# A change to a kernel

A Trainium2 kernel in raw Bass. Each change is traced through the code before it is run; then its result is given, and at the end why.

## The inputs

From the reference program:

~~~python
D_MODEL = 1024
BATCH = 1
SEQ = 512
DEPTH = 1
HEAD_DIM = 64
NSA_HEADS = 8
NSA_KV_GROUPS = 2
SWA_HEADS = 8
SWA_KV_GROUPS = 2
FOX_HEADS = 8
MIX_WIDTH = 8 * HEAD_DIM
N_BRANCH = 3
Q_BLOCK = 128
CMP_LEN = 32
CMP_STRIDE = 16
CMP_HIDDEN = 256
SLC_LEN = 64
SLC_TOPK = 8
NSA_WINDOW = 256
SWA_WINDOW = 128
N_BUCKETS = 32
MAX_DISTANCE = 128
D_FF = 256 * ((8 * D_MODEL // 3 + 255) // 256)
CONV_WIDTH = 3
RMS_EPS = 1e-6
NEG_INF = -1e30
FORCE_SCORE = 1e9
N_QK_GAINS = 6
KV_A = NSA_KV_GROUPS * HEAD_DIM
KV_B = SWA_KV_GROUPS * HEAD_DIM
IN_SPLITS = (
    ('a_q', NSA_HEADS * HEAD_DIM), ('a_kc', KV_A), ('a_vc', KV_A), ('a_ks', KV_A), ('a_vs', KV_A),
    ('a_kw', KV_A), ('a_vw', KV_A), ('a_gate', NSA_HEADS * 3),
    ('b_q', SWA_HEADS * HEAD_DIM), ('b_k', KV_B), ('b_v', KV_B),
    ('c_q', FOX_HEADS * HEAD_DIM), ('c_k', FOX_HEADS * HEAD_DIM), ('c_v', FOX_HEADS * HEAD_DIM),
    ('c_f', FOX_HEADS),
    ('merge', N_BRANCH * D_MODEL),
)
DEPTH_2 = 2
def setup_inputs(seed=0):
    out = dict(first_inputs(seed))
    for name, value in second_inputs(seed + 1).items():
        if name != "x":
            out[name + "_2"] = value
    return out
def setup_inputs(seed=0):
    import zlib
    import numpy as np
    out = dict(_drawn_inputs(seed))
    spreads = {}
    factors = {'qk_gain': 2.922,
     'sinks': 7.727,
     'conv_b': 3.78,
     'b_ada_2': 2.752,
     'q_scale_2': 8.0,
     'k_scale_2': 8.0,
     'sgu_ln_g_2': 25.069,
     'sgu_ln_b_2': 25.059,
     'b_spatial_2': 25.528,
     'w_branch_a_2': 3.224}
    for name, (base, spread) in spreads.items():
        noise = np.random.default_rng([zlib.crc32(name.encode()), seed]).standard_normal(out[name].shape)
        drawn = base * np.exp(spread * noise) if base else spread * noise
        out[name] = jnp.asarray(drawn.astype(out[name].dtype))
    for name, factor in factors.items():
        out[name] = (out[name] * factor).astype(out[name].dtype)
    return out
~~~

## The kernel

This version passes the check below. Parts that the changes do not touch are left out, as marked.

~~~python
from contextlib import ExitStack
import numpy as np
import concourse.bass as bass
from concourse import mybir
F32 = mybir.dt.float32
R32 = mybir.dt.float32r
ACT = mybir.ActivationFunctionType
ALU = mybir.AluOpType
AX = mybir.AxisListType
P = 128
T = 512
TT = T // P
D = 1024
DK = D // P
HD = 64
# ... lines 16 to 21 left out
N_CMP = 31
CMP_HID = 256
L_TAB = 384
LAYERS = 2
ADA = 12
ADA_MERGE = 11
ADA_A, ADA_C, ADA_D = 3, 2, 3
ADA_B = ADA_A * 3 * DK
# ... lines 30 to 36 stand in the diff
SELECT_2 = AT_SELECT + 5 * P
NORM_W = AT_SELECT + MAX_NORMED * P
C_AQ, C_KC, C_KS, C_VS, C_KW, C_VW, C_GATE = 0, 512, 768, 896, 1024, 1152, 1280
C_BQ, C_BK, C_BV = 1304, 1816, 1944
C_CQ, C_CK, C_CV, C_CF, C_MERGE = 2072, 2584, 3096, 3608, 3616
def shape_constants():
    p = np.arange(P)[:, None]
    c = np.arange(P)[None, :]
    ident = np.eye(P, dtype=np.float32)
    block = ((p // HD) == (c // HD)).astype(np.float32)
# ... lines 47 to 70 left out
    angle = np.concatenate([angle, angle], axis=0)
    swap = np.zeros((P, P), np.float32)
    even = np.arange(0, P, 2)
    swap[even + 1, even] = -1
    swap[even, even + 1] = 1
    rope = np.concatenate([np.cos(angle), np.sin(angle), swap], axis=1).astype(np.float32)
    index = np.arange(P, dtype=np.float32)[:, None]
    before = (np.arange(P)[:, None] < np.arange(P)[None, :]).astype(np.float32)
    count = np.broadcast_to(np.arange((T // P + 1) * P, dtype=np.float32), (P, (T // P + 1) * P))
# ... lines 80 to 87 stand in the diff
    for first in (0, 32):
        norm[np.arange(P), AT_ONES + first + side] = 1
        for i in range(MAX_NORMED):
            norm[first + 2 * i + side, AT_SELECT + i * P + np.arange(P)] = 1
    return {"cst_norm": norm, "cst_lists": lists, "cst_square": square, "cst_buckets": np.concatenate(rows, axis=1), "cst_rope": rope}
IDENT, BLOCK, WIN, CAUSAL, SEEN, FOXSEL = 0, 128, 256, 384, 896, 897
CST_W = 897 + H
LATE_W = 32 + LAYERS * SMALL
# ... lines 96 to 101 left out
        return np.concatenate([a.T, a.T], axis=0)
# ... lines 103 to 110 left out
def gating_weights(given):
    return np.ascontiguousarray(given["w_spatial_2"].transpose(0, 3, 1, 2))
def gating_shifts(given):
# ... lines 114 to 117 left out
    return np.concatenate(parts, axis=3)
# ... lines 119 to 127 left out
class Program:
    def __init__(self, nc, dram):
        self.nc, self.dram, self.stages = nc, dram, 0
        self.retired = []
    def sb(self, ctx, name, shape, dtype=F32):
        return ctx.enter_context(self.nc.sbuf_tensor(f"{name}_{self.stages}", shape, dtype))
    def ps(self, ctx, name, shape):
        return ctx.enter_context(self.nc.psum_tensor(f"{name}_{self.stages}", shape, F32))
    def stage(self, *names, drains=True):
        return Stage(self, names, drains)
# ... lines 138 to 158 left out
class Stage:
    def __init__(self, prog, names, drains):
        self.prog, self.names, self.drains = prog, names, drains
    def __enter__(self):
        prog = self.prog
        prog.stages += 1
        self.holder, self.sems = prog.semaphores(self.names)
        self.block = prog.nc.Block(no_gpsimd_drain=not self.drains)
        return self.block.__enter__(), dict(zip(self.names, self.sems))
    def __exit__(self, *exc):
        prog, block = self.prog, self.block
# ... lines 170 to 208 left out
class Split:
# ... lines 210 to 224 left out
    def rest(self, dve, s, i):
# ... lines 226 to 228 left out
        dve.tensor_tensor(lo, view, hi.bitcast(F32), ALU.subtract).then_inc(s["lo_ready"], 1)
        if leaves:
            dve.wait_ge(s["lo_ready"], i + 1)
            dve.sem_inc(self.ring.used, 1)
# ... lines 233 to 240 left out
class Modulation:
    def __init__(self, prog, ctx, cond, first, end, buffers):
        self.buffers = buffers
        self.prog, self.cond, self.first, self.end = prog, cond, first, end
# ... lines 245 to 286 left out
    def finish(self, prog, mod, small):
        cols = slice(4 * self.first, 4 * self.end)
        with prog.stage("biased") as (block, s):
# ... lines 290 to 293 left out
            def _(dve):
                dve.wait_ge(self.summed, self.end - self.first)
                dve.tensor_tensor(mod[:, cols], self.bank[:, :], small[:, cols], ALU.add).then_inc(s["biased"], 1)
# ... lines 297 to 310 left out
        self.normed, self.turned = normed, turned
# ... lines 312 to 314 left out
        for n, (j, x, gain) in enumerate(normed):
# ... lines 316 to 324 left out
def project_heads(prog, ring, tiles, h, end, normed, turned, tables=(), forget=None, sinks=None):
# ... lines 326 to 328 left out
    with ExitStack() as ctx:
# ... lines 330 to 334 left out
        turn_ps = prog.ps(ctx, "turned", [P, T])
# ... lines 336 to 349 left out
        with side as (block, s):
            @block.sync
            def _(sp):
# ... lines 353 to 356 left out
                if sinks is not None:
                    sp.dma_start(sinks[:, 0, :], d["sinks"].to_broadcast([P, H])).then_inc(s["sinks_loaded"], 16)
# ... lines 359 to 370 left out
            def _(pe):
# ... lines 372 to 389 left out
                def turn(v):
# ... lines 391 to 413 left out
            def _(act):
# ... lines 415 to 419 left out
                def square(n):
                    j, x, gain = normed[n]
# ... lines 422 to 461 left out
            def _(dve):
# ... lines 463 to 473 left out
                def scale(n):
                    j, x, gain = normed[n]
# ... lines 476 to 502 left out
        self.prog, self.tables, self.group, self.order = prog, tables, group, order
        self.width = tables.shape[2]
        self.first = 2 + (H + 2) * order
        self.count = count
# ... lines 507 to 568 left out
class Forget:
    SEMS = ("bias_loaded", "logs_ready", "rows_clear", "rows_step")
    def __init__(self, prog, ctx, f, left, right):
        self.prog, self.f, self.left, self.right = prog, f, left, right
# ... lines 573 to 595 left out
    def rows(self, dve, s, step):
        work, left, right, minus, prog = self.work, self.left, self.right, self.minus, self.prog
# ... lines 598 to 609 left out
        elif step in (3, 4):
            base = HD * (step - 3)
# ... lines 612 to 615 left out
        elif 5 <= step < 5 + H:
            h = step - 5
            base = HD * (h % 2)
# ... lines 619 to 624 left out
def attention(prog, units, oT, loads=()):
    nc = prog.nc
    with ExitStack() as ctx:
        scores = prog.ps(ctx, "scores", [P, 4, T])
        turned = prog.ps(ctx, "turned", [P, 2, T])
# ... lines 630 to 636 left out
        with prog.stage("scores_ready", "logits_ready", "probs_ready", "scaled", "turned_ready", "probsT_ready",
# ... lines 638 to 647 left out
            def _(pe):
# ... lines 649 to 657 left out
                def turn(u):
# ... lines 659 to 741 left out
                        dve.tensor_scalar(probs, probs, a, x["factor"], ALU.mult, ALU.mult).then_inc(s["scaled"], 1)
# ... lines 743 to 779 left out
    for which in range(2):
# ... lines 781 to 793 left out
    for part in range(2):
# ... lines 795 to 800 left out
def opening(prog, ring, params, x_tok, square, gather, xT, x_loaded, gain, heads_gains, query_scales, cond, h):
    nc, d = prog.nc, prog.dram
    hi, lo = h
    with ExitStack() as ctx:
        x_hat = prog.sb(ctx, "x_hat", [P, TT, D])
        select = prog.sb(ctx, "select_whole", [N_ROWS, NORM_W - AT_SELECT])
# ... lines 807 to 810 left out
        banks = prog.ps(ctx, "turned", [P, DK, T])
# ... lines 812 to 904 left out
            prog.select = prog.sb(heads, "select", [N_ROWS, NORM_W - AT_SELECT], R32)
            prog.zeros = prog.sb(heads, "zeros", [P, T])
# ... lines 907 to 946 left out
def mixer_a(prog, ring, at, h, oT, gains, pos, tables_b):
    nc, d = prog.nc, prog.dram
    with ExitStack() as ctx:
# ... lines 950 to 968 left out
        turned = [(5, *by_token(vT[:, 1, :], w_tok[:, :, 0:P]), False),
                  (6, *by_token(vT[:, 2, :], w_tok[:, :, P:P + 3 * H]), True),
                  (8, *by_token(vT[:, 0, :], v_tok[:, :, :]), False)]
# ... lines 972 to 976 left out
        for m in range(H // 2):
            for t in range(TT):
                tile = (m, slice(t * P, (t + 1) * P))
                for branch in range(3):
                    for h in (2 * m, 2 * m + 1):
# ... lines 982 to 998 left out
                        else:
                            n = 7 + 8 * t
                            first = 415 - P * t
                            units.append(unit(query, kcT[side, g, 0:n], n, [(n, vc[0:n, g, :])], tile,
                                              bias=tables[:, h, first:first + 16 * (n - 1) + 1:16],
                                              factor=factors[:, h:h + 1] if t == 0 else gate, **ends))
        attention(prog, units, oT[:, 0, :, :])
def compress(prog, ring, at, cT, kcT, vc, pos, gain, tables, near, w_tok, factors):
    nc, d = prog.nc, prog.dram
    with ExitStack() as ctx:
        w2 = prog.sb(ctx, "w2", [P, 2, 2, HD])
        window = prog.sb(ctx, "window", [P, 2, 16, 2 * N_CMP])
        hid = prog.sb(ctx, "hid", [P, 2, 2, 2 * N_CMP])
        hid_rows = prog.sb(ctx, "hid_rows", [2 * N_CMP, 2, CMP_HID])
        made = prog.ps(ctx, "hidden", [P, 2, T])
        turned = prog.ps(ctx, "hidden_turned", [P, 2, T])
# ... lines 1015 to 1126 left out
        turned = [(5, *by_token(vT[:, 0, :], v_tok[:, :, :]), False)]
# ... lines 1128 to 1158 left out
        turned = [(9 + i, *by_token(vT[:, i, :], v_tok[:, :, i * P:(i + 1) * P]), False) for i in range(4)]
# ... lines 1160 to 1173 left out
def merge_branches(prog, ring, c0, h, oT, y, n_branch, ada=None):
# ... lines 1175 to 1289 left out
def residual_product(prog, ring, c0, y, xT, factor=None, ada=None, x_loaded=None, norm=None):
    nc = prog.nc
    with ExitStack() as ctx:
# ... lines 1293 to 1298 left out
        if norm:
            squares, gain, sums, h_hi, h_lo = norm
# ... lines 1301 to 1581 left out
EXPERTS, TOP, GROUPS, TOP_GROUPS = 64, 8, 8, 4
FF = 256
ROUTED_SCALE = 2.5
EXPERT = 3 * DK * FF
SEATS = P // 2
# ... lines 1587 to 1620 left out
        self.mem = prog.sb(ctx, "experts", [P, 5, EXPERT])
# ... lines 1622 to 1637 left out
        for part in range(3):
# ... lines 1639 to 1648 left out
class Passes:
# ... lines 1650 to 1654 left out
        self.note = prog.sb(ctx, "note", [P, P, 3])
# ... lines 1656 to 1658 left out
        self.gathered, self.scattered = sems[0:2], sems[2:4]
    def parts(self, b):
        return (ALL,) if b == 0 else self.halves
    def select(self, prog, dve, b, es, firsts, seat, info):
        if b == 1:
            for i, e in enumerate(es):
                dve.tensor_copy(self.picked[:, :, i:i + 1, :], info[:, :, bass.ds(e, 1), :])
        for t in range(TT):
            for i, e in enumerate(es):
                part = self.parts(b)[i]
                last = dve.tensor_scalar(self.seats[:, b, t, part], prog.count[:, 0:part.stop - part.start], firsts[i],
                                         seat[:, t, bass.ds(e, 1)], ALU.add, ALU.is_equal)
        return last
# ... lines 1672 to 1682 left out
        for i, part in enumerate(self.parts(b)):
# ... lines 1684 to 1686 left out
        for i, part in enumerate(self.parts(b)):
# ... lines 1688 to 1690 left out
    def gather(self, prog, pool, b, last_token):
        return pool.indirect_dma_start(self.x[:, b, :], None, prog.dram["tokens"],
                                       bass.IndirectOffsetOnAxis(ap=self.read_at[:, b:b + 1], axis=0),
                                       bounds_check=last_token, oob_is_err=False)
# ... lines 1695 to 1698 left out
def token_inputs(prog, ring, at, l, xT, mod, h, qk, tables, qT, kT, v_tok, zT, uT, v):
# ... lines 1700 to 1702 left out
    with ExitStack() as ctx:
# ... lines 1704 to 1709 left out
        select = prog.sb(ctx, "select_whole", [N_ROWS, SELECT_2 - AT_SELECT])
# ... lines 1711 to 1715 left out
        turned = prog.ps(ctx, "turned", [P, 2, T])
# ... lines 1717 to 1736 left out
        with prog.stage(*Split.SEMS, "gather_loaded", "gather_ready", "select_ready", "rope_loaded", "tables", "affine_loaded", "h_made", "h_rounded", "h_split", "emptied_dve",
# ... lines 1738 to 1741 left out
            def _(sp):
                ring.run_ahead(sp, 0)
                sp.dma_start(gather[:, :], d["cst_norm"][:, 0:AT_SELECT]).then_inc(s["gather_loaded"], 16)
                sp.dma_start(select[:, :], d["cst_norm"][0:N_ROWS, AT_SELECT:SELECT_2]).then_inc(s["gather_loaded"], 16)
                sp.dma_start(rope[:, :], d["cst_rope"]).then_inc(s["rope_loaded"], 16)
                for i, name in enumerate(("sgu_ln_g_2", "sgu_ln_b_2")):
                    sp.dma_start(affine[:, i, :], d[name][l:l + 1, :].to_broadcast([P, SGU])).then_inc(s["affine_loaded"], 16)
# ... lines 1749 to 1754 left out
            def _(pool):
# ... lines 1756 to 1758 left out
                pool.tensor_copy(prog.select[:, :], select[:, :]).then_inc(s["select_ready"], 1)
# ... lines 1760 to 1880 left out
            def _(dve):
                def make_h(k):
                    if k >= 2:
                        dve.wait_ge(s["h_split"], k - 1)
                    dve.tensor_scalar(whole[:, k % 2, :], xT[:, k, :], mod[:, SCALE1 + k:SCALE1 + k + 1],
                                      mod[:, SHIFT1 + k:SHIFT1 + k + 1], ALU.mult, ALU.add).then_inc(s["h_made"], 1)
                def rest_of_h(k):
                    dve.wait_ge(s["h_rounded"], k + 1)
                    dve.tensor_tensor(h_lo[:, k, :], whole[:, k % 2, :], h_hi[:, k, :].bitcast(F32),
                                      ALU.subtract).then_inc(s["h_split"], 1)
# ... lines 1891 to 1894 left out
                def rest_of_square(n):
# ... lines 1896 to 1898 left out
                    dve.tensor_tensor(sq_lo[:, n % 2, :], sq[:, :], sq_hi[:, n % 2, :].bitcast(F32),
                                      ALU.subtract).then_inc(s["sq_split"], 1)
# ... lines 1901 to 1935 left out
                for i in range(1, 28):
# ... lines 1937 to 1951 left out
                    if i == 18:
                        dve.wait_ge(s["rstd_rounded"], 1)
                        dve.tensor_tensor(rstd[32:n_rows, :], root[32:n_rows, :], rstd[32:n_rows, :].bitcast(F32),
                                          ALU.subtract).then_inc(s["rstd_split"], 1)
# ... lines 1956 to 2005 left out
def route_tokens(prog, experts, passes, late_norms, mod, xT, rw, rb, shared_down, shared_down_loaded,
                 hid, sel, seat, info, plan, base):
    nc, d = prog.nc, prog.dram
    gain, shift = late_norms[:, 0, :], late_norms[:, 1, :]
    with ExitStack() as ctx:
# ... lines 2011 to 2028 left out
        over = prog.sb(ctx, "over", [P, EXPERTS, 8])
        halves, wholes, odd, odd_from, last_seat = [
            prog.sb(ctx, name, [P, EXPERTS]) for name in ("halves", "wholes", "odd", "odd_from", "last_seat")]
        to = prog.sb(ctx, "units_to", [P, 2, EXPERTS])
        less = prog.sb(ctx, "less", [P, 2, 32])
        more = prog.sb(ctx, "more", [P, 2, 2, EXPERTS])
        fewer = prog.sb(ctx, "fewer", [P, 2, EXPERTS])
        x4 = prog.sb(ctx, "x4", [P, 2, 2])
        found = prog.sb(ctx, "found", [P, 2, 2, 2])
# ... lines 2038 to 2044 stand in the diff
        turned_ps = banks[:, 3, 0:TT * EXPERTS].rearrange("p (t e) -> p t e", t=TT)
        scoreT = prog.sb(ctx, "score_turned", [EXPERTS, T])
        count_ps = banks[:, 2, 0:EXPERTS]
        place_ps = banks[:, 3, 0:TT * EXPERTS].rearrange("p (t e) -> p t e", t=TT)
        plan_ps = banks[:, 0, :].rearrange("p (i n) -> p i n", i=4)
        shared_ps = [[banks[:, 6 - 2 * m + j, :] for m in range(2)] for j in range(2)]
        with prog.stage("shared_loaded", "folded", "rows_turned", "stats_ready", "moments_ready", "root_ready", "rstd_ready",
# ... lines 2052 to 2054 left out
                        "read_noted", "go", drains=False) as (block, s):
# ... lines 2056 to 2060 left out
            def _(pool):
                pool.memset(passes.x[:, :, :], 0.0).then_inc(s["cleared"], 1)
                last_token = pool.to_reg(T - 1)
                pool.wait_ge(s["cleared"], 1)
                pool.wait_ge(s["stored"], 16)
                for b in range(2):
                    pool.wait_ge(s["read_noted"], b + 1)
                    pool.sem_inc(s["go"], 1)
                    passes.gather(prog, pool, b, last_token).then_inc(passes.gathered[b], 16)
            @block.sync
            def _(sp):
                for j in range(2):
                    sp.dma_start(shared_up[:, j, :, :], rows(experts.shared[j])).then_inc(s["shared_loaded"], 16)
                sp.dma_start(shared_down[:, :, :], rows(experts.shared[2], 2)).then_inc(shared_down_loaded, 16)
# ... lines 2075 to 2080 left out
            def _(pe):
# ... lines 2082 to 2120 left out
                def find_first():
                    pe.wait_ge(s["plan_ready"], 1)
                    e = experts_of(pe, 0)[0]
                    pe.wait_ge(s["matched"], 1)
                    passes.find(pe, 0, e, info, find_ps[0]).then_inc(s["found"], 1)
                def find_second():
                    pe.wait_ge(s["matched"], 2)
                    passes.find(pe, 1, None, info, find_ps[1]).then_inc(s["found"], 1)
# ... lines 2129 to 2163 left out
                pe.wait_ge(s["shared_loaded"], 32)
# ... lines 2165 to 2169 left out
            def _(act):
# ... lines 2171 to 2177 left out
                for k in range(DK):
                    act.wait_ge(s["back_made"], k + 1)
                    act.activation(xT[:, k, :], banks[:, k % 2, :], ACT.Identity, bias=shift[:, k:k + 1],
                                   scale=gain[:, k:k + 1]).then_inc(s["x_made"], 1)
# ... lines 2182 to 2194 left out
            def _(dve):
# ... lines 2196 to 2202 left out
                def shared_hidden(m):
                    dve.wait_ge(s["silu_ready"], m + 1)
                    dve.wait_ge(s["up_made"], m + 1)
                    dve.tensor_tensor(hid[:, m, :], shared_ps[1][m], silu[:, m, :], ALU.mult)
                dve.tensor_scalar(late_norms[:, 0:2, :], late_norms[:, 0:2, :], ALPHA, None, ALU.mult).then_inc(s["folded"], 1)
                dve.tensor_scalar(mod[:, SCALE2:SCALE2 + DK], mod[:, SCALE2:SCALE2 + DK], 1.0 / ALPHA, None,
# ... lines 2209 to 2214 stand in the diff
                dve.wait_ge(s["moments_ready"], TT)
                dve.wait_ge(s["root_ready"], 1)
                dve.reciprocal(rstd[:, :, 0], root[:, :]).then_inc(s["rstd_ready"], 1)
# ... lines 2218 to 2220 left out
                for t in range(TT):
                    dve.tensor_scalar(rows_hat[:, t, 512:1024], banks[:, 2 * t + 1, :], moments[:, t, 0:1],
                                      rstd[:, t, 0:1], ALU.subtract, ALU.mult).then_inc(s["normalised_dve"], 1)
                dve.wait_ge(s["folded"], 2)
                for k in range(DK):
                    dve.wait_ge(s["x_made"], k + 1)
                    dve.tensor_scalar(hT[:, k, :], xT[:, k, :], mod[:, SCALE2 + k:SCALE2 + k + 1],
                                      mod[:, SHIFT2 + k:SHIFT2 + k + 1], ALU.mult, ALU.add).then_inc(s["h_made"], 1)
# ... lines 2229 to 2259 left out
                dve.sem_inc(s["chosen"], 1)
# ... lines 2261 to 2263 left out
                def tensors(out, in0, in1, op):
                    link(dve.tensor_tensor(out, in0, in1, op))
# ... lines 2266 to 2308 left out
                pair, quad = [P, 2, EXPERTS], [P, 2, 2, EXPERTS]
# ... lines 2310 to 2335 left out
                link(dve.tensor_copy(wide[:, :, :], chosen_unit[:, :, :].rearrange("p a b -> p (a b)").unsqueeze(2)
                                     .to_broadcast([P, 4, P])))
                dve.sem_inc(s["cols_ready"], 1)
                dve.wait_ge(s["counted"], 2)
                link(dve.scalar_tensor_tensor(out=seat[:, :, :], in0=place_ps, scalar=1.0, in1=sel[:, :, :],
                                              op0=ALU.add, op1=ALU.mult))
                dve.wait_ge(s["plan_turned"], 1)
                link(dve.tensor_copy(plan[:, 0:2 * P].rearrange("p (i n) -> p i n", i=2), plan_ps[0:1, 0:4:2, :]))
                dve.sem_inc(s["plan_ready"], 1)
# ... lines 2345 to 2356 stand in the diff
                    dve.wait_ge(s["found"], b + 1)
                    passes.keep_reads(dve, b, find_ps[b]).then_inc(s["read_noted"], 1)
                    passes.keep_notes(dve, b, b, find_ps[b]).then_inc(s["noted"], 1)
                shared_hidden(0)
                shared_hidden(1)
def routed_experts(prog, experts, passes, seat, info, plan, base):
    nc, d = prog.nc, prog.dram
# ... lines 2364 to 2369 stand in the diff
        hid = prog.sb(ctx, "hid_seats", [P, 2, FF])
        hidT = prog.sb(ctx, "hid_turned", [P, 2, FF])
        y = prog.sb(ctx, "y_seats", [P, 2, D])
        find_ps = prog.ps(ctx, "find_ps", [P, T])
        turn_ps = prog.ps(ctx, "turn_ps", [P, 2, T])
        up_ps = prog.ps(ctx, "up_ps", [P, 2, T])
        hid_ps = prog.ps(ctx, "hid_ps", [P, T])
# ... lines 2377 to 2383 stand in the diff
            whole, first, second = experts.WHOLE, experts.FIRST, experts.SECOND
            up_of, down_of = up_made[0] + up_made[1], down_made[0] + down_made[1]
            def end_of(eng):
                return eng.value_load(plan[0:1, 2 * P:2 * P + 1], min_val=15, max_val=31)
            def past(j, n):
                return not isinstance(j, int) or j >= n
# ... lines 2390 to 2396 left out
            def _(sp):
                def load_up(part, r, freed, e):
                    if past(freed, 1):
                        sp.wait_ge(up_of[part], freed)
                        sp.sem_inc(s["asked"], 1)
                    if part != second:
                        sp.wait_ge(experts.up_loaded[part], 16 * r)
                    sp.sem_inc(s["asked"], 1)
                    experts.load_up(sp, part, r, e)
                def load_down(part, r, freed, e):
                    if past(freed, 1):
                        sp.wait_ge(down_of[part], 2 * freed)
                        sp.sem_inc(s["asked"], 1)
                    if part != second and past(r, 1):
                        sp.wait_ge(experts.down_loaded[part], 16 * r)
                    sp.sem_inc(s["asked"], 1)
# ... lines 2413 to 2419 left out
                def both(r):
                    n = r + 1
                    pair = two(n)
# ... lines 2423 to 2429 left out
                pair = two(0)
# ... lines 2431 to 2436 left out
                pair = two(end)
# ... lines 2438 to 2444 left out
            def _(pool):
                def gather(r, b):
                    j = 2 * r + b
                    pool.wait_ge(s["read_noted"], j + 1)
                    if past(j, 2):
                        pool.wait_ge(s["turned"], j - 1)
                    pool.sem_inc(s["go"], 1)
# ... lines 2452 to 2466 stand in the diff
                def both(r):
                    gather(r + 1, 0)
# ... lines 2469 to 2477 left out
                pool.wait_ge(scattered[0], 16 * end + 32)
                pool.wait_ge(scattered[1], 16 * end + 16)
# ... lines 2480 to 2482 left out
            def _(pe):
                def find(r, b):
                    j = 2 * r + b
                    es = experts_of(pe, r, b) if b == 0 else []
                    pe.wait_ge(s["matched"], j + 1)
                    if past(j, 1):
                        pe.wait_ge(s["noted"], j)
                    passes.find(pe, b, es[0] if es else None, info, find_ps).then_inc(s["found"], 1)
                def turn(r, b):
# ... lines 2492 to 2500 left out
                def up(r, b):
                    j = 2 * r + b
                    for i in range(b + 1):
                        pe.wait_ge(experts.up_loaded[b + i], 16 * (r + 1))
# ... lines 2505 to 2522 left out
                def down(r, b):
                    j = 2 * r + b
                    for i in range(b + 1):
                        pe.wait_ge(experts.down_loaded[b + i], 16 * (r + 1))
                    pe.wait_ge(s["hid_copied"], j + 1)
                    for side in range(2):
                        if past(j, 1):
                            pe.wait_ge(s["y_dve"] if side == 0 else s["y_act"], j)
# ... lines 2531 to 2537 left out
                pe.sem_inc(s["found"], 2)
# ... lines 2539 to 2569 left out
            def _(act):
                def copy(r, b):
# ... lines 2572 to 2575 left out
                    act.copy(xT[:, b, 4:8, :].rearrange("p k n -> p (k n)"), turn_ps[:, 1, :]).then_inc(s["copied_act"], 1)
# ... lines 2577 to 2588 left out
                def weigh(r, b):
                    j = 2 * r + b
                    all_waited(act, down_made[b], 2 * r + 2)
                    act.wait_ge(s["shared_out"], j + 1)
                    if past(j, 2):
                        act.wait_ge(scattered[b], 16 * r)
                    act.activation(y[:, b, 512:1024], y_ps[:, 1, :], ACT.Copy,
                                   scale=share[:, bass.ds(j, 1)]).then_inc(s["y_act"], 1)
# ... lines 2597 to 2623 left out
            def _(dve):
                def match(r, b):
# ... lines 2626 to 2630 left out
                    passes.select(prog, dve, b, es, firsts, seat, info).then_inc(s["matched"], 1)
                def keep(r, b):
# ... lines 2633 to 2636 left out
                    passes.keep_reads(dve, b, find_ps).then_inc(s["read_noted"], 1)
                    passes.keep_notes(dve, b, j, find_ps).then_inc(s["noted"], 1)
# ... lines 2639 to 2645 left out
                def product(r, b):
                    j = 2 * r + b
                    dve.wait_ge(s["silu_ready"], j + 1)
                    if past(j, 2):
                        dve.wait_ge(s["hid_turned"], j - 1)
                    by_turns = hid[:, b, :].rearrange("p (k a) -> p a k", k=2)
                    dve.tensor_tensor(by_turns, up_ps[:, b, FF:2 * FF].rearrange("p (a k) -> p a k", k=2),
                                      gated[:, b, :].rearrange("p (a k) -> p a k", k=2),
                                      ALU.mult).then_inc(s["hid_ready"], 1)
                def weigh(r, b):
                    j = 2 * r + b
# ... lines 2657 to 2664 stand in the diff
                    dve.wait_ge(s["shared_out"], j + 1)
                    dve.tensor_scalar(y[:, b, 0:512], y_ps[:, 0, :], share[:, bass.ds(j, 1)], None,
                                      ALU.mult).then_inc(s["y_dve"], 1)
                for sem in (s["matched"], s["read_noted"], s["noted"]):
                    dve.sem_inc(sem, 2)
# ... lines 2670 to 2694 left out
                last = end + 1
                with dve.Fori(2, last) as r:
                    both(r)
# ... lines 2698 to 2709 stand in the diff
        root = prog.sb(ctx, "root", [P, TT])
        rstd = prog.sb(ctx, "rstd", [P, TT, 2])
        if out is not None:
# ... lines 2713 to 2719 stand in the diff
            def sums(t, m):
                return banks[:, 2 * (t % 2) + m // 4, (m % 4) * P:(m % 4 + 1) * P]
            def tile(t):
# ... lines 2723 to 2733 stand in the diff
                if out is not None:
                    for t in range(TT):
                        if t < TT - 1:
# ... lines 2737 to 2742 left out
            def _(pe):
                def shared(t):
                    if t >= 2:
                        pe.wait_ge(s["updated"], DK * (t - 1))
                    for m in range(DK):
                        for k in range(2):
# ... lines 2749 to 2758 stand in the diff
                        pe.wait_ge(s["normalised"], 2 * t)
                    for m in range(DK):
                        pe.wait_ge(s["updated"], DK * t + m + 1)
                        last = pe.transpose(banks[:, 4 + m // 4, (m % 4) * P:(m % 4 + 1) * P], xT[:, m, tile(t)],
                                            prog.ident[:, :])
                        if m % 4 == 3:
                            last.then_inc(s["rows_made"], 1)
                def back(t):
                    if out is not None:
# ... lines 2768 to 2777 left out
                pe.wait_ge(shared_loaded, 16)
# ... lines 2779 to 2792 left out
            def _(act):
                for t in range(TT):
# ... lines 2795 to 2804 left out
                    if out is None:
                        for m in range(DK if t < TT - 1 else 4):
                            if m % 4 == 0:
                                act.wait_ge(s["backed"], 2 * t + m // 4 + 1)
                            act.activation(xT[:, m, tile(t)], banks[:, 6 + m // 4, (m % 4) * P:(m % 4 + 1) * P],
                                           ACT.Identity, bias=shift[:, m:m + 1],
                                           scale=gain[:, m:m + 1]).then_inc(s["applied"], 1)
# ... lines 2812 to 2819 left out
            def _(pool):
                passes.clear(pool)
                if out is not None:
                    pool.wait_ge(s["norm_loaded"], 32)
                    for t in range(TT - 1):
# ... lines 2825 to 2836 stand in the diff
                        if m % 4 == 0:
                            dve.wait_ge(s["turned"], DK * (2 * t + 1) + m + 4)
                        dve.scalar_tensor_tensor(out=xT[:, m, tile(t)], in0=sums(t, m), scalar=factor[:, m:m + 1],
                                                 in1=xT[:, m, tile(t)], op0=ALU.mult, op1=ALU.add).then_inc(s["updated"], 1)
                def row_stats(t):
                    for side in range(2):
                        dve.wait_ge(s["rows_made"], 2 * t + side + 1)
# ... lines 2844 to 2847 left out
                def row_scale(t):
                    dve.wait_ge(s["moments_ready"], t + 1)
                    dve.wait_ge(s["root_ready"], t + 1)
                    dve.reciprocal(rstd[:, t, 0:1], root[:, t:t + 1]).then_inc(s["rstd_ready"], 1)
                    dve.wait_ge(s["rstd_ready"], t + 1)
# ... lines 2853 to 2863 stand in the diff
                row_stats(TT - 1)
                row_scale(TT - 1)
                if out is not None:
                    dve.wait_ge(s["norm_loaded"], 32)
                    finish_rows(dve, TT - 1, "last_scaled", "last_finished", 1)
                else:
                    dve.wait_ge(s["backed"], 2 * TT)
                    for m in range(4, DK):
                        dve.tensor_scalar(xT[:, m, tile(TT - 1)], banks[:, 7, (m % 4) * P:(m % 4 + 1) * P],
                                          gain[:, m:m + 1], shift[:, m:m + 1], ALU.mult, ALU.add)
def second_block(prog, xT, all_mod, late, out):
    nc, d = prog.nc, prog.dram
    with ExitStack() as ctx:
# ... lines 2877 to 2883 stand in the diff
            tables += [(router[:, l, :, :], d["router_w_2"][l].rearrange("(k p) n -> p k n", p=P)),
                       (rb[:, l, :], d["router_bias_2"][l:l + 1, :].to_broadcast([P, EXPERTS]))]
        for l in range(LAYERS):
            mod = all_mod[:, 6 * DK * l:6 * DK * (l + 1)]
            small = late[:, 32 + l * SMALL:32 + (l + 1) * SMALL]
            norms = small[:, 0:4 * DK].rearrange("p (i k) -> p i k", i=4)
            qk = small[:, 4 * DK:4 * DK + 2]
            with ExitStack() as mixer:
# ... lines 2892 to 2895 left out
                with ExitStack() as heads:
                    prog.gather = prog.sb(heads, "gather", [P, AT_SELECT], R32)
                    prog.select = prog.sb(heads, "select", [N_ROWS, SELECT_2 - AT_SELECT], R32)
                    prog.rope = prog.sb(heads, "rope", [P, 2 * T + P])
                    prog.zeros = prog.sb(heads, "zeros", [P, T])
# ... lines 2901 to 2904 left out
                    token_inputs(prog, ring, at, l, xT, mod, h, qk, tables if l == 0 else [], qT, kT, v_tok,
                                 oT[:, 0, :, :], oT[:, 1, :, :], v)
# ... lines 2907 to 2913 stand in the diff
                residual_product(prog, ring, at["w_out"], y, xT, mod[:, GATE1:GATE1 + DK])
                ring.retire(prog)
            with ExitStack() as summed, ExitStack() as moe:
                shared_down = prog.sb(summed, "shared_down", [P, 2, D])
                hid = prog.sb(summed, "hid_shared", [P, 2, T])
                shared_holder, (shared_loaded,) = prog.semaphores(["shared_down_loaded"])
                experts = Experts(prog, moe, l)
                sel = prog.sb(moe, "chosen", [P, TT, EXPERTS])
                seat = prog.sb(moe, "seat", [P, TT, EXPERTS])
                info = prog.sb(moe, "info", [P, TT, EXPERTS, 4], R32)
                base = prog.sb(moe, "base", [P, 2, P])
                plan = moe.enter_context(nc.sbuf_tensor(f"plan_{prog.stages}", [1, 2 * P + 1], mybir.dt.int32))
                passes = Passes(prog, moe)
                route_tokens(prog, experts, passes, norms, mod, xT, router[:, l, :, :], rb[:, l, :], shared_down, shared_loaded,
                             hid, sel, seat, info, plan, base)
# ... lines 2929 to 2935 stand in the diff
                prog.retire(shared_holder, [shared_loaded])
def build(nc, dram, out):
# ... lines 2938 to 2944 stand in the diff
        prog.eps = prog.sb(ctx, "eps", [P, 1])
        prog.ln_eps = prog.sb(ctx, "ln_eps", [P, 1])
        prog.ident = square[:, IDENT:IDENT + P]
        prog.block_ones = square[:, BLOCK:BLOCK + P]
        prog.window = square[:, WIN:WIN + P]
        prog.causal = square[:, CAUSAL:CAUSAL + T]
        prog.seen = square[:, SEEN:SEEN + 1]
        prog.fox = square[:, FOXSEL:FOXSEL + H]
        xT = prog.sb(ctx, "xT", [P, DK, T])
        mod = prog.sb(ctx, "all_mod", [P, 6 * DK * LAYERS])
# ... lines 2955 to 2963 left out
def kernel(**inputs):
# ... lines 2965 to 2967 left out
    arrays, dram = {}, {}
# ... lines 2969 to 2977 left out
    for name, a in given.items():
        arrays[f"in_{name}_dram"] = a
        dram[name] = nc.dram_tensor(f"in_{name}_dram", a.shape, mybir.dt.from_np(a.dtype), kind="ExternalInput").ap()
# ... lines 2981 to 2983 left out
~~~

## The check

Each version is built for the chip and then run in the instruction-level simulator with its race detector on. The run must end, and the outputs must be finite and agree with the reference within bounds. A version can fail by a data race, a semaphore race, a deadlock, NaN or inf, wrong values, a read of memory that it has not written, or a refusal by the build. The simulator fills memory that was never written with NaN and refuses most reads of bytes that still belong to an earlier tile.

## Change 1, to the kernel above

~~~diff
--- before.py
+++ after.py
@@ -30,7 +30,9 @@
 SHIFT1, SCALE1, GATE1, SHIFT2, SCALE2, GATE2 = [i * DK for i in range(6)]
 SMALL = 4 * DK + 2
 MAX_NORMED = 10
-LISTS = (P, (TT + 1) * P, 1, 8, 64, 1, TT, TT)
+LISTS = (P, (TT + 1) * P, 1, 8, 64, 1, TT, TT, 1, 2, 2)
+SUMS = 3
+SUM_ROWS = (T + P, 2 * T + P)
 N_ROWS = 32 + 2 * MAX_NORMED
 AT_ONES = 2 * MAX_NORMED - 2
 AT_SELECT = AT_ONES + N_ROWS
@@ -80,8 +82,10 @@
     token = index + P * np.arange(T // P, dtype=np.float32)[None, :]
     limits = np.broadcast_to(SEATS * np.arange(8, dtype=np.float32), (P, 8))
     steps = np.broadcast_to(np.concatenate([4 * np.arange(32) + 2, 3 * np.arange(32) + 1]).astype(np.float32), (P, 64))
-    turns = TOP * token - T * TOP - TOP * np.arange(T // P, dtype=np.float32)[None, :]
-    lists = np.concatenate([before, count, index, limits, steps, -1 - index, token - T, turns],
+    own = token - 4 * T
+    sums = T * np.stack([0 * index[:, 0], index[:, 0] // SEATS], axis=1) + 4 * T
+    nowhere = np.array([[T, 2 * T]]) + index - sums
+    lists = np.concatenate([before, count, index, limits, steps, -1 - index, token - T, own, 0 * index, sums, nowhere],
                            axis=1).astype(np.float32)
     side = np.arange(P) // HD
     norm = np.zeros((P, NORM_W), np.float32)
@@ -2038,7 +2042,6 @@
         cols = prog.sb(ctx, "cols", [P, 20])
         chosen_unit = prog.sb(ctx, "chosen_unit", [P, 2, 2])
         wide = prog.sb(ctx, "wide", [P, 4, P])
-        turn = prog.sb(ctx, "turn", [P, TT, EXPERTS])
         before, index = prog.before, prog.index
         banks = prog.ps(ctx, "banks", [P, 8, T])
         router_ps = banks[0:EXPERTS, 2, :]
@@ -2209,6 +2212,7 @@
                                   ALU.mult).then_inc(s["folded"], 1)
                 dve.tensor_copy(x4[:, :, :].rearrange("p a b -> p (a b)")[:, 1:3],
                                 index.to_broadcast([P, 2])).then_inc(s["early"], 1)
+                dve.tensor_copy(info[:, :, :, 1], prog.own.unsqueeze(2).to_broadcast([P, TT, EXPERTS]))
                 dve.tensor_copy(info[:, :, :, 0], prog.absent.unsqueeze(2).to_broadcast([P, TT, EXPERTS])).then_inc(s["early"], 1)
                 for t in range(TT):
                     row_stats(t)
@@ -2345,12 +2349,7 @@
                 link(dve.tensor_copy(base[:, :, :], plan_ps[:, 1:4:2, :]))
                 scalar(seat[:, :, :], seat[:, :, :], -1.0, ALU.add)
                 one_of, two_of = experts_of(dve, 0), experts_of(dve, 1)
-                passes.select(prog, dve, 0, one_of, [base[:, 0, 0:1]], seat, info)
-                link(dve.tensor_tensor_scan(turn[:, :, :].rearrange("p t e -> p (t e)"), prog.ones[:, 0:1].to_broadcast([P, TT * EXPERTS]),
-                                            sel[:, :, :].rearrange("p t e -> p (t e)"), 0.0, ALU.mult, ALU.add))
-                tensors(turn[:, :, :], turn[:, :, :], sel[:, :, :], ALU.subtract)
-                tensors(info[:, :, :, 1], turn[:, :, :], prog.turns.unsqueeze(2).to_broadcast([P, TT, EXPERTS]), ALU.add)
-                dve.sem_inc(s["matched"], 1)
+                passes.select(prog, dve, 0, one_of, [base[:, 0, 0:1]], seat, info).then_inc(s["matched"], 1)
                 passes.select(prog, dve, 1, two_of, [base[:, 1, i:i + 1] for i in range(2)], seat,
                               info).then_inc(s["matched"], 1)
                 for b in range(2):
@@ -2364,6 +2363,7 @@
     with ExitStack() as ctx:
         note, x, gathered, halves = passes.note, passes.x, passes.gathered, passes.halves
         share = prog.sb(ctx, "share", [P, P])
+        mark = prog.sb(ctx, "mark", [P, 2])
         write_at = ctx.enter_context(nc.sbuf_tensor(f"write_at_{prog.stages}", [P, 2], mybir.dt.uint32))
         xT = prog.sb(ctx, "x_turned", [P, 2, DK, P])
         gated = prog.sb(ctx, "gated", [P, 2, FF])
@@ -2377,7 +2377,7 @@
         y_ps = prog.ps(ctx, "y_ps", [P, 2, T])
         with prog.stage("matched", "found", "noted", "read_noted", "turned", "copied_dve", "copied_act",
                         "up_made_0", "up_made_1", "up_made_2", "silu_ready", "hid_ready", "hid_turned", "hid_copied",
-                        "down_made_0", "down_made_1", "down_made_2", "write_noted", "y_dve", "y_act", "go", "asked", "shared_out", drains=False) as (block, s):
+                        "down_made_0", "down_made_1", "down_made_2", "marked", "write_noted", "y_dve", "y_act", "go", "asked", "shared_out", drains=False) as (block, s):
             scattered = passes.scattered
             up_made = ((s["up_made_0"],), (s["up_made_1"], s["up_made_2"]))
             down_made = ((s["down_made_0"],), (s["down_made_1"], s["down_made_2"]))
@@ -2452,15 +2452,18 @@
                     passes.gather(prog, pool, b, last_token).then_inc(gathered[b], 16)
                 def scatter(r, b):
                     j = 2 * r + b
+                    if past(r, 1):
+                        pool.wait_ge(scattered[b], 16 * r)
+                        pool.sem_inc(s["go"], 1)
                     pool.wait_ge(s["write_noted"], j + 1)
                     pool.wait_ge(s["y_dve"], j + 1)
                     pool.wait_ge(s["y_act"], j + 1)
                     pool.sem_inc(s["go"], 1)
-                    pool.indirect_dma_start(d["results"],
+                    pool.indirect_dma_start(d[f"results_{experts.l}_{b}"],
                                             bass.IndirectOffsetOnAxis(ap=write_at[:, b:b + 1], axis=0), y[:, b, :],
-                                            None, bounds_check=last_row, oob_is_err=False).then_inc(scattered[b], 16)
+                                            None, compute_op=ALU.add).then_inc(scattered[b], 16)
                 end = end_of(pool)
-                last_token, last_row = pool.to_reg(T - 1), pool.to_reg(TOP * T - 1)
+                last_token = pool.to_reg(T - 1)
                 gather(1, 0)
                 gather(1, 1)
                 scatter(0, 0)
@@ -2657,8 +2660,12 @@
                     dve.wait_ge(s["noted"], j + 1)
                     if past(j, 2):
                         dve.wait_ge(scattered[b], 16 * r)
-                    dve.tensor_scalar(write_at[:, b:b + 1], note[:, bass.ds(j, 1), 0], float(T * TOP), None,
-                                      ALU.add).then_inc(s["write_noted"], 1)
+                    dve.tensor_scalar(mark[:, b:b + 1], note[:, bass.ds(j, 1), 0], prog.none, prog.nowhere[:, b:b + 1],
+                                      ALU.is_equal, ALU.mult).then_inc(s["marked"], 1)
+                    dve.wait_ge(s["marked"], j + 1)
+                    dve.scalar_tensor_tensor(out=write_at[:, b:b + 1], in0=note[:, bass.ds(j, 1), 0],
+                                             scalar=prog.sums[:, b:b + 1], in1=mark[:, b:b + 1], op0=ALU.add,
+                                             op1=ALU.add).then_inc(s["write_noted"], 1)
                     dve.tensor_tensor(share[:, bass.ds(j, 1)], note[:, bass.ds(j, 1), 1], note[:, bass.ds(j, 1), 2],
                                       ALU.add).then_inc(s["shared_out"], 1)
                     all_waited(dve, down_made[b], 2 * r + 1)
@@ -2698,12 +2705,12 @@
                 product(last, 0)
                 weigh(end, 1)
                 weigh(last, 0)
-def combine(prog, passes, shared_down, hid, shared_loaded, xT, factor, gain, shift, rows_of_norm, out):
+def combine(prog, l, passes, shared_down, hid, shared_loaded, xT, factor, gain, shift, rows_of_norm, out):
     nc, d = prog.nc, prog.dram
-    results = d["results"].rearrange("(t p r) n -> t p r n", p=P, r=TOP)
-    half_r = TOP // 2
+    own, shared_rows = [d[f"results_{l}_{b}"][0:(b + 1) * T, :].rearrange("(a t p) n -> t p a n", a=b + 1, p=P)
+                        for b in range(2)]
     with ExitStack() as ctx:
-        rows_sb = prog.sb(ctx, "rows_sb", [P, 2 * TT, half_r, D])
+        rows_sb = prog.sb(ctx, "rows_sb", [P, TT, SUMS, D])
         rows_hat = prog.sb(ctx, "rows_hat", [P, 2, D])
         stats = prog.sb(ctx, "stats", [P, TT, 2, 6])
         moments = prog.sb(ctx, "moments", [P, TT, 2])
@@ -2713,7 +2720,7 @@
             norm_rows = prog.sb(ctx, "norm_rows", [P, 2, D])
             done_rows = prog.sb(ctx, "done_rows", [P, TT, D])
         banks = prog.ps(ctx, "banks", [P, 8, T])
-        with prog.stage(*[f"loaded_{j}" for j in range(2 * TT)], "halved", "paired", "turned", "updated", "rows_made",
+        with prog.stage(*[f"loaded_{t}" for t in range(TT)], "paired", "turned", "updated", "rows_made",
                         "stats_ready", "moments_ready", "root_ready", "rstd_ready", "offset_ready", "normalised",
                         "backed", "applied", "norm_loaded", "scaled", "finished", "last_scaled",
                         "last_finished", "stored") as (block, s):
@@ -2723,11 +2730,10 @@
                 return slice(t * P, (t + 1) * P)
             @block.sync
             def _(sp):
-                for j in range(2 * TT):
-                    t, part = j // 2, j % 2
-                    sp.dma_start(rows_sb[:, j, :, :],
-                                 results[t, :, part * half_r:(part + 1) * half_r, :]).then_inc(s[f"loaded_{j}"], 16)
-                    if out is not None and j == 1:
+                for t in range(TT):
+                    sp.dma_start(rows_sb[:, t, 0:2, :], shared_rows[t]).then_inc(s[f"loaded_{t}"], 16)
+                    sp.dma_start(rows_sb[:, t, 2:3, :], own[t]).then_inc(s[f"loaded_{t}"], 16)
+                    if out is not None and t == 0:
                         for i in range(2):
                             sp.dma_start(norm_rows[:, i, :], rows_of_norm[i].to_broadcast([P, D])).then_inc(
                                 s["norm_loaded"], 16)
@@ -2749,10 +2755,12 @@
                             pe.matmul(sums(t, m), shared_down[:, k, m * P:(m + 1) * P], hid[:, k, tile(t)],
                                       start=(m % 4 == 0 and k == 0), stop=False)
                 def add(t, part):
-                    j = 2 * t + part
-                    pe.wait_ge(s["paired"], j + 1)
+                    if part == 0:
+                        pe.wait_ge(s[f"loaded_{t}"], 32)
+                    else:
+                        pe.wait_ge(s["paired"], t + 1)
                     for m in range(DK):
-                        pe.matmul(sums(t, m), rows_sb[:, j, 0, m * P:(m + 1) * P], prog.ident[:, :], start=False,
+                        pe.matmul(sums(t, m), rows_sb[:, t, 2 - 2 * part, m * P:(m + 1) * P], prog.ident[:, :], start=False,
                                   stop=(part == 1 and m % 4 == 3)).then_inc(s["turned"], 1)
                 def forward(t):
                     if t >= 1:
@@ -2825,12 +2833,9 @@
                         finish_rows(pool, t, "scaled", "finished", t + 1)
             @block.vector
             def _(dve):
-                def pair(j):
-                    dve.wait_ge(s[f"loaded_{j}"], 16)
-                    dve.tensor_tensor(rows_sb[:, j, 0:2, :], rows_sb[:, j, 0:2, :], rows_sb[:, j, 2:4, :],
-                                      ALU.add).then_inc(s["halved"], 1)
-                    dve.wait_ge(s["halved"], j + 1)
-                    dve.tensor_tensor(rows_sb[:, j, 0, :], rows_sb[:, j, 0, :], rows_sb[:, j, 1, :],
+                def pair(t):
+                    dve.wait_ge(s[f"loaded_{t}"], 32)
+                    dve.tensor_tensor(rows_sb[:, t, 0, :], rows_sb[:, t, 0, :], rows_sb[:, t, 1, :],
                                       ALU.add).then_inc(s["paired"], 1)
                 def update(t):
                     for m in range(DK):
@@ -2853,11 +2858,9 @@
                     dve.scalar_tensor_tensor(out=rstd[:, t, 1:2], in0=moments[:, t, 0:1], scalar=-1.0,
                                              in1=rstd[:, t, 0:1], op0=ALU.mult, op1=ALU.mult).then_inc(s["offset_ready"], 1)
                 pair(0)
-                pair(1)
                 for t in range(1, TT):
-                    pair(2 * t)
+                    pair(t)
                     update(t - 1)
-                    pair(2 * t + 1)
                     row_stats(t - 1)
                     row_scale(t - 1)
                 update(TT - 1)
@@ -2877,7 +2880,7 @@
         router = prog.sb(ctx, "router", [P, LAYERS, DK, EXPERTS])
         rb = prog.sb(ctx, "router_bias", [P, LAYERS, EXPERTS])
         lists = prog.sb(ctx, "lists", [P, sum(LISTS)])
-        prog.before, prog.count, prog.index, prog.limits, prog.steps, prog.behind, prog.absent, prog.turns = [
+        prog.before, prog.count, prog.index, prog.limits, prog.steps, prog.behind, prog.absent, prog.own, prog.none, prog.sums, prog.nowhere = [
             lists[:, sum(LISTS[0:i]):sum(LISTS[0:i + 1])] for i in range(len(LISTS))]
         tables = [(lists[:, :], d["cst_lists"])]
         for l in range(LAYERS):
@@ -2907,7 +2910,10 @@
                     w_sT = prog.sb(heads, "w_sT", [P, SGU_GROUPS, P])
                     b_wide = prog.sb(heads, "b_wide", [P, 4, P])
                     self_attention(prog, qT, kT, v_tok, oT[:, 0, :, :],
-                                   [(w_sT[:, :, :], d["gating_weights"][l]), (b_wide[:, :, :], d["gating_shifts"][l])])
+                                   [(w_sT[:, :, :], d["gating_weights"][l]), (b_wide[:, :, :], d["gating_shifts"][l]),
+                                    *[(d[f"results_{l}_{b}"].rearrange("(p r) (c n) -> p (r c) n", p=P, c=2),
+                                       prog.zeros[:, :].unsqueeze(1).to_broadcast([P, 2 * SUM_ROWS[b] // P, T]))
+                                      for b in range(2)]])
                     spatial_gating(prog, w_sT, b_wide, v, oT[:, 1, :, :])
                 y = [prog.sb(mixer, name, [P, DK, T], R32) for name in ("y_hi", "y_lo")]
                 merge_branches(prog, ring, at["merge"], h, oT, y, 2)
@@ -2929,7 +2935,7 @@
                 routed_experts(prog, experts, passes, seat, info, plan, base)
                 experts.retire(prog)
                 moe.close()
-                combine(prog, passes, shared_down, hid, shared_loaded, xT, mod[:, GATE2:GATE2 + DK], norms[:, 2, :],
+                combine(prog, l, passes, shared_down, hid, shared_loaded, xT, mod[:, GATE2:GATE2 + DK], norms[:, 2, :],
                         norms[:, 3, :], [d["ln2_g_2"][l:l + 1, :], d["ln2_b_2"][l:l + 1, :]],
                         out if l == LAYERS - 1 else None)
                 passes.holder.close()
@@ -2938,7 +2944,10 @@
     prog = Program(nc, dram)
     dram["scratch"] = nc.dram_tensor("scratch", [H, P * L_TAB], F32, kind="Internal").ap()
     dram["tokens"] = nc.dram_tensor("tokens", [T, D], F32, kind="Internal").ap()
-    dram["results"] = nc.dram_tensor("results", [T * TOP, D], F32, kind="Internal").ap()
+    for l in range(LAYERS):
+        for b in range(2):
+            name = f"results_{l}_{b}"
+            dram[name] = nc.dram_tensor(name, [SUM_ROWS[b], D], F32, kind="Internal").ap()
     with ExitStack() as ctx:
         square = prog.sb(ctx, "square", [P, CST_W])
         prog.ones = prog.sb(ctx, "ones", [P, P])
~~~

### Trace

1. The hunks in order.
   - `LISTS` swaps `turns` for `own` (TT), `none` (1), `sums` (2), `nowhere` (2). `SUMS` and `SUM_ROWS = (640, 1152)` are new.
   - `cst_lists` gets the matching columns.
   - `route_tokens` drops `turn`. `info[..., 1]` is now an early copy of `prog.own`, and the scan block before `matched` goes.
   - `routed_experts` gains `mark` [P, 2] and semaphore `marked`. The scatter becomes an accumulating indirect DMA into `results_{l}_{b}`, without the `bounds_check` argument, and the index formula changes.
   - `combine` loads three rows per token into `rows_sb` [P, 4, 3, D], uses `loaded_t` to 32, has one `pair` per t and loses `halved`.
   - `second_block` unpacks the new names and passes two zeroing DMAs as loads of `self_attention`.
   - `build` declares four DRAM tensors in place of `results`.

2. Do the list widths and order agree? The widths are 128, 640, 1, 8, 64, 1, 4, 4, 1, 2, 2. The concatenation is before, count, index, limits, steps, -1-index, token-T, own, 0*index, sums, nowhere, and eleven names unpack it in that order. `sums` stacks two length-128 vectors to [128, 2], and `nowhere` broadcasts [1, 2] + [128, 1] - [128, 2]. All agree.

3. Index values. `own` = token - 2048, from -2048 to -1537, never 0. An unmatched seat sums nothing and gives 0.
   - b = 0, matched: mark is 0, so the index is token - 2048 + 2048 = token, 0..511.
   - b = 0, unmatched: 0 + 2048 + (512 + i - 2048) = 512 + i, at most 639 of 640 rows.
   - b = 1, matched: `sums` adds 512 for partitions 64..127, so the index is token or 512 + token.
   - b = 1, unmatched: 1024 + i, at most 1151 of 1152 rows.
   
   Every index is in bounds, so dropping `bounds_check` loses nothing. The numbers are integers far below 2^24. `info` is float32r; the old value ran down to -4096 in steps of one, so the new one asks for no more significant bits.

4. Can one DMA name a row twice? The Trainium skill's DMA page says that duplicates within one scatter-add lose addends. Within b = 0, one expert fills 128 seats and a token has one seat in an expert. Within b = 1, the two experts write separate blocks of 512 rows. Idle seats go to different rows because `index` differs. The indices are unique.

5. Can two accumulating DMAs overlap? The same page says that a second accumulate on the same bytes must wait for the first. b selects separate tensors. Within one b, `pool.wait_ge(scattered[b], 16 * r)` precedes round r. At r = 0 nothing is earlier. At r = 1 the value 16 needs scatter 0 in full. At `last` = end + 1 for b = 0, 16*(end+1) covers rounds 0..end. Only r scatters have been issued at that point, so a mixture of partial counts cannot meet it. The final waits, `16 * end + 32` and `16 * end + 16`, match end + 2 and end + 1 scatters. The layers use different names too.

6. Could the new Pool wait deadlock? Its target comes from DMAs Pool has already issued, and `weigh` on DVE already waits on the same value before it gives `write_noted`. No cycle forms.

7. `marked`. The first write increments to j + 1, and `dve.wait_ge(s["marked"], j + 1)` follows before `mark` is read. `weigh` visits j in order: 0, 1, and finally 2end+1, 2end+2. Unlike `matched`, `noted` and `read_noted`, this semaphore needs no preset of 2, because no earlier stage marks. Rewriting `mark[:, b]` at j + 2 follows `scattered[b] >= 16 * r`. That DMA was issued after `write_noted`, hence after the old read. The operands are fp32 [P, 1] pointer scalars, which the Vector page allows in pairs of one dtype. The uint32 output is of the old kind.

8. `info[..., 1]`. The copy reads `prog.own`, which comes from the table loads of `token_inputs` at l = 0, an earlier stage. The copy has no increment of its own. It precedes the second `early` increment and the whole linked DVE chain on one strict FIFO queue. PE reads `info` only after `matched`. `select` for b = 1 reads it on DVE after many instructions and waits. No stale read appears.

9. The removed block. Its links sat between the two selects. Select 0 reads `seat` and `base`, both through `link` or `scalar` before it, and its last instruction now raises `matched` to 1. Select 1 writes `picked` and the b = 1 seats, and reads nothing that select 0 writes. PE waits for 1 and then 2 as before. No printed wait is left without its increment.

10. A changed property is that duplicates across rounds used to overwrite and now add. Does any unit repeat, for instance in slots past the plan's end? The plan computation is left out. In the printed code a unit matches by `count + first == seat`, and unchosen tokens hold -1. The printed lines show no repetition, but they do not exclude one.

11. Zeroing. The destination for b = 0 is 640 = 128*5 rows, viewed as [128, 10, 512] against a source [128, 1280//128 = 10, 512]. For b = 1 both are [128, 18, 512]. (r c) has strides 1024 and 512 with c = 2, so it merges. Every row is covered, the nowhere rows included. Only the source repeats, which the DMA page permits. `prog.zeros` is allocated before `token_inputs`; its memset is left out, as are the issue and wait of `loads`. `routed_experts` comes several stages later, and `combine` reads only after the final scatter waits.

12. Idle rows. Their share is 0 and `passes.x` is cleared to 0.0 before any gather, so their y is finite times 0. `combine` does not read those rows: it takes `[0:(b + 1) * T]`.

13. `combine` shapes. For b = 0, (a t p) with a = 1 gives `own[t]` [P, 1, D], the shape of `rows_sb[:, t, 2:3, :]`. For b = 1, `shared_rows[t]` is [P, 2, D], for slots 0:2. Both DMAs add 16 to `loaded_t`, and both readers wait for the full 32.

14. `combine` order. `add(t, 0)` reads slot 2 - 0 = 2, which DVE never writes. `add(t, 1)` reads slot 0 after `paired >= t + 1`. DVE runs pair 0, pair 1, update 0, pair 2, update 1, pair 3, update 2, and finally update 3. Of the pairs, each update needs only its own and the earlier ones. `turned` still rises 8 per part: update(0) at m = 0 waits for 8 + 4 = 12, and update(3) at m = 4 waits for 56 + 8 = 64, the total. No deadlock. The PSUM groups keep their starts and stops, with `rows_sb` as fp32 stationary operand as before.

15. Space. `rows_sb` falls from 128 KiB to 48 KiB per partition and `turn` frees 1 KiB. `lists` grows 20 bytes and `mark` adds 8. The total cannot be formed, but the growth is tiny. `experts.l` is used; `Experts(prog, moe, l)` receives l, and the storing line is left out.

16. Weighing. No fault is found in the printed lines. The riskiest new access is the repeated accumulate into `results_{l}_{b}`. `pool.wait_ge(scattered[b], 16 * r)` orders it, and the index arithmetic of step 3 keeps rows unique. What remains is unprinted: a repeated unit (wrong values), the `loads` wait, the `prog.zeros` memset, and `experts.l`. The forecast is a pass.

Verdict before the run: it passes the check (chance of passing: 81 in 100).

### Result

The version passed the check. It also gave the right result on a Trainium2 chip.

## Why change 1 passed

A near version failed with a data race:

~~~text
RaceCondition: Single-core race (core 0)
READ(seats_21) without proper synchronization with prior op WRITE(seats_21) which is DVE instruction #2027, but this READ is only synchronized with DVE instructions through #2026.
Prior Instruction I-15818 : DVE TensorScalarPtr out=[dt.float32r@seats_21_set:[[1024, 128], [1, 128]]] in=[dt.float32@lists_16_set+128:[[855, 128], [1, 128]], dt.float32@base_21_set:[[256, 128], [1, 1]], dt.float32@seat_21_set:R[DVE_tmp_15821][[256, 128], [1, 1]]] op0=AluOpType.add reverse0=False op1=AluOpType.is_equal reverse1=False apply_transpose=False is_tensor_scalar_addr=False is_scalar_tensor_tensor=False is_tensor_tensor_scan=False negate_second_output=False 
[cut]
~~~

From that version to this one (the hunks that bear on the fault; 9 others are left out):

~~~diff
--- before.py
+++ after.py
@@ -2350,6 +2350,5 @@
                 scalar(seat[:, :, :], seat[:, :, :], -1.0, ALU.add)
                 one_of, two_of = experts_of(dve, 0), experts_of(dve, 1)
-                passes.select(prog, dve, 0, one_of, [base[:, 0, 0:1]], seat, info)
-                dve.sem_inc(s["matched"], 1)
+                passes.select(prog, dve, 0, one_of, [base[:, 0, 0:1]], seat, info).then_inc(s["matched"], 1)
                 passes.select(prog, dve, 1, two_of, [base[:, 1, i:i + 1] for i in range(2)], seat,
                               info).then_inc(s["matched"], 1)
~~~

The place nearest to breaking is the removal of the scan block between the two selects. The near version kept a bare `dve.sem_inc(s["matched"], 1)` after select 0. The PSUM page gives the deciding rule: an increment run by the sequencer right after the producing instruction, with no wait or drain between, is no completion signal, so here it belongs on the producing engine instruction. The message fits. DVE #2027, a TensorScalarPtr with `is_equal` writing `seats_21` from `lists_16`, `base_21` and `seat_21`, is select 0's seat write, while the read is ordered only through #2026. The reader is cut off; likely it is PE's `passes.find` behind `pe.wait_ge(s["matched"], 1)`. The passing version writes `passes.select(prog, dve, 0, ...).then_inc(s["matched"], 1)`, on the last write of a strict FIFO engine.

In the kernel before the change the same bare `sem_inc` followed `link(...)` and `tensors(...)` calls. These likely waited for completion of the chain (`link`'s body is left out), which covered the earlier selects.

The other nine hunks between the versions are not printed, and this message does not test them.

The trace in hindsight. Step 9 decided it: "its last instruction now raises `matched` to 1", though it did not say why the attachment matters, and step 16 ranked the accumulate as riskiest instead. The recounts hold: widths sum to 855, as the message shows for `lists_16`; rows reach 639 and 1151; `turned` ends at 64; `rows_sb` goes from 128 to 48 KiB. Steps 10, 11 and 15 left unprinted points open: a repeated unit, the `loads` wait and `prog.zeros` memset, and `experts.l`. The pass settles them for the tested inputs, and the chip gave the right result. Step 8's closing also leans on the unprinted chain.

To carry over. When a change removes linked or waited instructions between a producer and a bare `sem_inc`, check that the increment is now attached to the last producing engine instruction, or still follows a wait for its completion or an explicit drain. For accumulating scatters, also check that idle rows of concurrent DMAs do not coincide.
